# A change to a kernel

A Trainium2 kernel in raw Bass. Each change is traced through the code before it is run; then its result is given, and at the end why.

## The inputs

From the reference program:

~~~python
D_MODEL = 1024
BATCH = 1
SEQ = 512
DEPTH = 2
N_MIXERS = 2
SB_HEADS = 16
SB_HEAD_DIM = D_MODEL // SB_HEADS
Q_BLOCK = 128
HG_EXPAND = 128
HG_HEADS = D_MODEL // HG_EXPAND
HG_KEY_DIM = HG_EXPAND
HG_VAL_DIM = D_MODEL // HG_HEADS
HG_CHUNK = 64
D_FF = 4 * D_MODEL
N_SB = (DEPTH + N_MIXERS - 1) // N_MIXERS
N_HG = DEPTH // N_MIXERS
EPS = 1e-6
CHUNK = 64
CONV_K = 4
GLA_HEADS = 4
GLA_DK = 64
GLA_DV = 128
GLA_QK = GLA_HEADS * GLA_DK
GLA_WIDTH = GLA_HEADS * GLA_DV
GLA_GATE_RANK = 16
GLA_GATE_TEMP = 16.0
DIFF_HEADS = 4
DIFF_DH = 64
DIFF_DV = 2 * DIFF_DH
DIFF_QK = DIFF_HEADS * 2 * DIFF_DH
DIFF_WIDTH = DIFF_HEADS * DIFF_DV
MIX_WIDTH = GLA_WIDTH + DIFF_WIDTH
GLA_CONV_WIDTH = 2 * GLA_QK + GLA_WIDTH
SPLIT_SIZES = (GLA_QK, GLA_QK, GLA_WIDTH, GLA_GATE_RANK, GLA_WIDTH,
               DIFF_QK, DIFF_QK, DIFF_WIDTH, DIFF_WIDTH)
IN_WIDTH = 2 * GLA_QK + 2 * GLA_WIDTH + GLA_GATE_RANK + 2 * DIFF_QK + 2 * DIFF_WIDTH
_drawn_inputs = setup_inputs
def setup_inputs(seed=0):
    out = dict(first_inputs(seed))
    for name, value in second_inputs(seed + 1).items():
        if name != "x":
            out[name + "_2"] = value
    return out
def setup_inputs(seed=0):
    import zlib
    import numpy as np
    out = dict(_drawn_inputs(seed))
    spreads = {}
    factors = {'norm_gains': 2.988,
     'sb_q_gain': 8.0,
     'sb_k_gain': 8.0,
     'hg_norm_gain': 8.0,
     'b_ada_2': 3.701,
     'norm_g_2': 8.0,
     'w_gk_2': 3.286,
     'b_gk_2': 8.0,
     'gla_norm_g_2': 8.0,
     'qn_g_2': 8.0,
     'kn_g_2': 8.0,
     'lam_q1_2': 8.0,
     'lam_k1_2': 8.0,
     'lam_q2_2': 6.952,
     'lam_k2_2': 8.0,
     'diff_norm_g_2': 8.0}
    for name, (base, spread) in spreads.items():
        noise = np.random.default_rng([zlib.crc32(name.encode()), seed]).standard_normal(out[name].shape)
        drawn = base * np.exp(spread * noise) if base else spread * noise
        out[name] = __import__('jax').numpy.asarray(drawn.astype(out[name].dtype))
    for name, factor in factors.items():
        out[name] = (out[name] * factor).astype(out[name].dtype)
    return out
~~~

## The kernel

This version passes the check below. Parts that the changes do not touch are left out, as marked.

~~~python
import math
from contextlib import ExitStack
import numpy as np
import concourse.bass as bass
from concourse import mybir
P = 128
SEQ = 512
D_MODEL = 1024
KT = D_MODEL // P
ST = SEQ // P
D_FF = 4 * D_MODEL
FH = D_FF // 2 // P
# ... lines 13 to 18 stand in the diff
CHUNK = 64
NCH = SEQ // CHUNK
DIFF_HEADS = 4
GLA_PAIRS = 2
# ... lines 23 to 31 left out
T_ATT = 0
T_ATT_O = T_ATT + 3 * PAIRS
# ... lines 34 to 43 left out
GLA_Q, GLA_K, GLA_V, GLA_R, GLA_Z, DIFF_Q, DIFF_K, DIFF_V, DIFF_Z = 0, 256, 512, 1024, 1040, 1552, 2064, 2576, 3088
B2_COLUMNS = [GLA_R]
for _p in range(GLA_PAIRS):
    B2_COLUMNS += [GLA_Q + P * _p, GLA_K + P * _p, GLA_V + 2 * P * _p, GLA_V + 2 * P * _p + P, GLA_Z + 2 * P * _p,
# ... lines 48 to 56 stand in the diff
    at, n = {}, 0
    for name, width in [("ng00", KT), ("ng01", KT), ("ng10", KT), ("ng11", KT), ("qg", 1), ("kg", 1), ("hgg", 1),
                        ("c", KT)]:
        at[name] = n
# ... lines 61 to 68 left out
class At:
    def __init__(self, rep, j=None, body=0):
        if isinstance(j, int):
            rep, j = rep + j * body, None
        self.rep, self.j, self.body = rep, j, body
    def __add__(self, k):
        return At(self.rep + k, self.j, self.body)
    def of(self, mul, add=0):
        v = self.rep * mul + add
        return v if self.j is None else self.j * (self.body * mul) + v
# ... lines 79 to 81 left out
    def map(self, mul, add=0):
        return At(self.rep * mul + add, self.j, self.body * mul)
def build_program(nc, stream, ada_w, x_in, vecs_in, mats_in, lvmask_in, wgk_in, y_out):
    with ExitStack() as ctx:
        def sb(name, shape, dt):
            return ctx.enter_context(nc.sbuf_tensor(name, shape, dt))
        def psum(name, shape):
            return ctx.enter_context(nc.psum_tensor(name, shape, F32))
        def sem(name):
            return ctx.enter_context(nc.semaphore(name))
        x = sb("x", [P, KT, SEQ], F32)
        h_hi = sb("h_hi", [P, KT, SEQ], F32R)
        h_lo = sb("h_lo", [P, KT, SEQ], F32R)
        raw = sb("raw", [P, RAW, KT, P], F32)
        w_hi = sb("w_hi", [P, 2, KT, P], F32R)
        w_lo = sb("w_lo", [P, 2, KT, P], F32R)
        a_hi0 = sb("a_hi0", [P, KT, SEQ], F32R)
# ... lines 99 to 105 stand in the diff
        sml = sb("sml", [P, 64], F32)
        acc = sb("acc", [P, SEQ], F32)
        wgk = sb("wgk", [GATE_RANK, 2, 2 * P], F32)
        scr = sb("scr", [P, 17, SEQ], F32)
        with nc.sbuf_tensor("a_hi1", [P, KT, SEQ], F32R) as a_hi1, nc.sbuf_tensor("a_lo1", [P, KT, SEQ], F32R) as a_lo1:
            pass
        scr2 = sb("scr2", [P, 16, SEQ], F32)
        def a_hi(k):
            return a_hi0[:, k] if k < KT else a_hi1[:, k - KT]
# ... lines 115 to 124 stand in the diff
        whi_ready = sem("whi_ready")
        wlo_ready = sem("wlo_ready")
        tile_used = sem("tile_used")
        x_ready = sem("x_ready")
# ... lines 129 to 138 left out
        matr_ready = sem("matr_ready")
# ... lines 140 to 142 left out
        def ev(name):
            if name not in s:
                s[name] = sem(name)
            return s[name]
        def vec(name, k=0):
            return vecs[:, VC[name] + k:VC[name] + k + 1]
# ... lines 149 to 158 left out
        def split_hi(act, t):
            act.wait_ge(raw_in[raw_slot(t)], raw_count(t))
            if t.rep >= 2:
                act.wait_ge(tile_used, t.of(1, -1))
            nc.scalar.activation(w_hi[:, t.rep % 2], raw[:, raw_slot(t)], ACT.Copy).then_inc(whi_ready, 1)
        def split_lo(pool, t):
            pool.wait_ge(whi_ready, t.of(1, 1))
            nc.gpsimd.tensor_tensor(w_lo[:, t.rep % 2], raw[:, raw_slot(t)], w_hi[:, t.rep % 2].bitcast(F32),
                                    ALU.subtract).then_inc(wlo_ready, 1)
        def gemm(pe, t, o, rhs, kts, first, last, waits=None, free=None):
            pe.wait_ge(wlo_ready, t.of(1, 1))
            if free:
                pe.wait_ge(*free)
            bank = ps_g[o % 2]
            for n, (k, kk) in enumerate(kts):
                if waits is not None:
                    waits(pe, k)
                hi, lo = rhs(k)
                for m, (w, r) in enumerate([(w_hi, hi), (w_hi, lo), (w_lo, hi)]):
                    ins = nc.tensor.matmul(bank[:], w[:, t.rep % 2, kk], r, start=(first and n == 0 and m == 0),
                                           stop=(last and n == len(kts) - 1 and m == 2))
            if kts[-1][1] == KT - 1:
                ins.then_inc(tile_used, 1)
        def h_rhs(k):
# ... lines 183 to 185 left out
        ALL = [(k, k) for k in range(KT)]
        H1, H2 = ALL[:KT // 2], ALL[KT // 2:]
        def absolute(dst, src):
            return nc.vector.tensor_scalar(dst.bitcast(I32), src.bitcast(I32), 0x7FFFFFFF, None, ALU.bitwise_and)
# ... lines 190 to 230 left out
        def lo_part(dve, n, k, shift):
            dve.wait_ge(hhi_ready, KT * n + k + 1)
            hi = h_hi[:, k].bitcast(F32)
            nc.vector.scalar_tensor_tensor(h_lo[:, k], tmp_x[k % 2], shift(k), hi, ALU.add,
                                           ALU.subtract).then_inc(h_ready, 1)
# ... lines 236 to 238 left out
        def resid_dve(dve, t, d, r, q, gate=None, squares=True, down=False, nxt=None):
            dve.wait_ge(tile_used, t.of(1, 1))
            xd, bank = x[:, d.v], ps_g[(d if down else t).rep % 2][:]
            if down:
                dve.wait_ge(x_ready, r.v)
                nc.vector.tensor_tensor(tmp_x[0], bank, rstd_x, ALU.mult).then_inc(scaled, 1)
                dve.wait_ge(scaled, r.of(1, 1 - (KT if r.rep < 3 * KT else 2 * KT)))
                nc.vector.tensor_tensor(xd, tmp_x[0], xd, ALU.add).then_inc(x_ready, 1)
            elif gate is None:
                nc.vector.tensor_tensor(xd, bank, xd, ALU.add).then_inc(x_ready, 1)
            else:
                nc.vector.scalar_tensor_tensor(xd, bank, gate(d), xd, ALU.mult, ALU.add).then_inc(x_ready, 1)
# ... lines 251 to 254 left out
        def sum_dve(dve, q):
            dve.wait_ge(xsq_ready, q.of(1, 1))
            dve.wait_ge(acc_ready, q.v)
            nc.vector.tensor_tensor(acc[:], acc[:], xsq[q.rep % 2], ALU.add).then_inc(acc_ready, 1)
# ... lines 259 to 265 left out
        def prologue_act(act):
            c3 = small[:, 16:24]
            act.wait_ge(matr_ready, 3)
            act.activation(c3, c3, ACT.Exp, scale=-1.0).then_inc(csil_act, 1)
            act.wait_ge(csil_act, 1)
# ... lines 271 to 276 stand in the diff
                self.sq_ready, self.stat_ready = sem(name + "_sq_ready"), sem(name + "_stat_ready")
                self.ln_done, self.rstd_ready = sem(name + "_ln_done"), sem(name + "_rstd_ready")
            def act_square(self, act, n, src):
                if n.rep:
                    act.wait_ge(self.stat_ready, n.v)
                act.activation(self.sq, src, ACT.Square).then_inc(self.sq_ready, 1)
            def pe_stat(self, pe, n):
                pe.wait_ge(self.sq_ready, n.of(1, 1))
                if n.rep:
                    pe.wait_ge(self.ln_done, n.v)
                nc.tensor.matmul(ps_s[:], mats[:, self.mat], self.sq, start=True,
                                 stop=True).then_inc(self.stat_ready, 1)
            def act_rstd(self, act, n, used, k):
                act.wait_ge(self.stat_ready, n.of(1, 1))
                if n.rep:
                    act.wait_ge(used, k)
                act.activation(self.rstd, ps_s[:], ACT.Ln, bias=small[:, 0:1],
                               scale=1.0 / self.width).then_inc(self.ln_done, 1)
# ... lines 295 to 314 stand in the diff
                self.abs_ready, self.exp_done = sem(name + "_abs_ready"), sem(name + "_exp_done")
                self.ln_ready, self.ready = sem(name + "_ln_ready"), sem(name + "_ready")
            def dve_abs(self, dve, n, src):
                if n.rep:
                    dve.wait_ge(self.ready, n.v)
                absolute(self.buf, src).then_inc(self.abs_ready, 1)
            def act(self, act, n):
                act.wait_ge(self.abs_ready, n.of(1, 1))
                act.activation(self.buf, self.buf, ACT.Exp, scale=-1.0).then_inc(self.exp_done, 1)
                act.wait_ge(self.exp_done, n.of(1, 1))
                act.activation(self.buf, self.buf, ACT.Ln, bias=1.0).then_inc(self.ln_ready, 1)
            def dve_min(self, dve, n, src, dst):
# ... lines 327 to 396 stand in the diff
            drain = a and not g
            def free(i):
# ... lines 399 to 456 stand in the diff
                    act.wait_ge(lam_dot, 1)
# ... lines 458 to 502 stand in the diff
            ins.then_inc(au_ready, 1)
        def att_qk_dve(dve, g, k, dst, gain):
            dve.wait_ge(att_unit.rstd_ready, g.of(2, k + 1))
# ... lines 506 to 540 stand in the diff
            with eng.Fori(0, (n - 4) // 2) as j:
                for k in range(2):
                    step(eng, At(k + 3, j, 2), At(k + 2, j, 2), At(k + 1, j, 2))
# ... lines 544 to 549 left out
        def out_begun_pe(pe, T, R, ready, kts):
            for d in range(2):
                gemm(pe, At(T + d), T + d, a_rhs, kts, False, True, ready)
            for d in range(2, KT):
                gemm(pe, At(T + d), T + d, a_rhs, ALL, True, True, None, (x_ready, R + d - 1))
# ... lines 555 to 561 left out
        def out_pool(pool, T, last=False):
# ... lines 563 to 632 left out
        def ffn_act(act, m, T, n, R, Q, nxt=None):
            for half in range(2):
                for quarter in (2 * half, 2 * half + 1):
                    dst = a_hi0 if quarter % 2 == 0 else a_hi1
# ... lines 637 to 677 left out
        def ffn_dve(dve, m, T, n, R, Q, nxt=None):
            dve.wait_ge(nrstd_ready, n + 1)
            clear_acc(dve, n)
            for half in range(2):
                for quarter in (2 * half, 2 * half + 1):
                    hi, lo = (a_hi0, a_lo0) if quarter % 2 == 0 else (a_hi1, a_lo1)
                    for j in quarter_loop(dve, m, quarter):
                        for k in range(4):
# ... lines 686 to 695 left out
                            nc.vector.tensor_tensor(lo[:, at], s_b[k % 2], hi[:, at].bitcast(F32),
                                                    ALU.subtract).then_inc(a_ready, 1)
# ... lines 698 to 702 left out
            nc.vector.tensor_tensor(mod[:, m], ps_t[:, 0:MOD_TILES], vecs[:, VC[f"b_ada{m}"]:VC[f"b_ada{m}"] + MOD_TILES],
                                    ALU.add).then_inc(mod_ready, 1)
            dve.wait_ge(mod_ready, 2 * m + 1)
            g = vecs[:, VC[f"norm_g{m}"]:VC[f"norm_g{m}"] + KT]
            nc.vector.scalar_tensor_tensor(mod[:, m, KT:2 * KT], mod[:, m, KT:2 * KT], 1.0, g, ALU.add,
                                           ALU.mult).then_inc(mod_ready, 1)
            dve.wait_ge(mod_ready, 2 * m + 2)
        kk, bb, hv, qq, sg = ([scr[:, 2 * i + k] for k in range(2)] for i in range(5))
        ls_b, lf_b, u1_b, hsq_b, hrstd_b, u0_b = (scr[:, 10 + i] for i in range(6))
        u_b, kf_b, ot_b = [u0_b, u1_b], u0_b, hsq_b
# ... lines 713 to 719 stand in the diff
        hd_ready, he_ready, hqk_ready, hlev_ready, hsel_done = (ev("hd_ready"), ev("he_ready"), ev("hqk_ready"),
                                                                ev("hlev_ready"), ev("hsel_done"))
# ... lines 722 to 729 stand in the diff
            if n == 0:
                pe.wait_ge(hk_ready, a.of(1, 1))
                pe.wait_ge(hq_ready, a.of(1, 1))
# ... lines 733 to 742 left out
            for i in range(ST):
# ... lines 744 to 748 left out
                ins = nc.tensor.matmul(out, k[:, ts], rhs, start=True, stop=True)
            ins.then_inc(hlev_ready, 1)
        def hg_inter_pe(pe, a):
            def part(bank, col, k, j):
# ... lines 753 to 758 left out
            part(2, 3, kv_b[:, 0:P], 2).then_inc(hinter_ready, 1)
            pe.wait_ge(hsel_done, a.of(NL, 7))
            part(0, 0, kv_b[:, P:2 * P], 3)
            part(0, 1, kv_b[:, 2 * P:3 * P], 3).then_inc(hinter_ready, 1)
        INTER = {(0, 1): 0, (1, 2): 1, (2, 3): 2, (0, 2): 3, (1, 3): 4, (0, 3): 5}
        def hg_pv_pe(pe, a):
            pe.wait_ge(hsel_done, a.of(8, 8))
            pe.wait_ge(hsi_ready, a.of(2, 2))
            pe.wait_ge(h_turn.done, a.of(1, 1))
            pe.wait_ge(hot_ready, a.v)
            for i in range(ST):
                for j in range(i, ST):
                    s = sd_b[:, P * i:P * i + P] if i == j else si_b[:, P * INTER[i, j]:P * INTER[i, j] + P]
                    ins = nc.tensor.matmul(ps_o[:, P * j:P * j + P], hv[a.rep % 2][:, P * i:P * i + P], s,
# ... lines 773 to 775 left out
        def hg_pe(pe, g, a, b):
# ... lines 777 to 779 left out
            drain = a and not g
# ... lines 781 to 821 left out
        def hg_front_act(act, g, part):
# ... lines 823 to 830 left out
            else:
                n = g.map(3, part - 1)
                dst, done = (qq[par], hqe_ready) if part == 2 else (sg[par], hsg_ready)
# ... lines 834 to 869 left out
        def hg_front_dve(dve, g, part, stage=0):
# ... lines 871 to 1021 left out
        FIRST_TILE = {it: 1 + 6 * it[1] if it[0] == "gla" else 1 + 6 * GLA_PAIRS + 4 * it[1] for it in ITEMS}
# ... lines 1023 to 1036 left out
        BACK = {("gla", "gla"): {0: [("decay",)], 1: [("decay2",)], 2: [("turn", 0)], 4: [("turn", 1)],
# ... lines 1038 to 1049 left out
        def schedule():
# ... lines 1051 to 1053 left out
            for it in ITEMS + [None]:
# ... lines 1055 to 1062 left out
                if before:
                    back = BACK[before[0], it[0] if it else "diff"]
# ... lines 1065 to 1089 left out
        def parity(it):
            return ITEMS.index(it) % 2
        res = [[scr[:, 6 * i + k] for k in range(6)] for i in range(2)]
        cv_b, bls_b, gx_b, glr_b = [scr[:, 12], scr[:, 13]], scr[:, 14], scr[:, 15], scr[:, 16]
        gb_b = [scr2[:, 0], scr2[:, 1]]
        bsq_b, brstd_b, bot_b, bvT_b = (scr2[:, 2 + i] for i in range(4))
        dec_b, ktok_b, vtok_b = scr2[:, 6], scr2[:, 7], [scr2[:, 8], scr2[:, 9]]
# ... lines 1097 to 1103 stand in the diff
                                                                ev("cv_done"), ev("dv_ready"))
        glr_ready, gate_ready, gx_ready, gb_ready = ev("glr_ready"), ev("gate_ready"), ev("gx_ready"), ev("gb_ready")
        gdec_ready, gdec_exp, gdec_end, gk_ready = ev("gdec_ready"), ev("gdec_exp"), ev("gdec_end"), ev("gk_ready")
        gu_ready, gs_ready, go_ready = ev("gu_ready"), ev("gs_ready"), ev("go_ready")
        ds_ready, dmask_ready, dmax_ready, dneg_ready, dexp_ready = (ev("ds_ready"), ev("dmask_ready"),
                                                                     ev("dmax_ready"), ev("dneg_ready"), ev("dexp_ready"))
# ... lines 1110 to 1139 left out
        def b2_pe(pe, l):
            T = T_B2 + l * B2_TILES
            for s in STEPS:
# ... lines 1143 to 1154 left out
                elif s[0] == "out":
                    d, k0, k1 = s[1:]
# ... lines 1157 to 1166 left out
                elif s[0] == "turn":
                    src = {"k": res[parity(it)][1], 0: res[parity(it)][2], 1: res[parity(it)][3], "v": bvT_b}[s[1]]
# ... lines 1169 to 1177 left out
                    for i in range(ST):
                        ts = slice(P * i, P * i + P)
                        ins = nc.tensor.transpose(ps_t[:, ts], src[:, ts], mats[:, M_ID])
                    ins.then_inc(b_turn.turned, 1)
                elif s[0] == "update":
                    pe.wait_ge(b_turn.done, nth(TURNS, ("k", it), l).v + 1)
                    for c in range(NCH):
                        r = slice(CHUNK * (c % 2), CHUNK * (c % 2) + CHUNK)
                        for m in range(2):
                            ins = nc.tensor.matmul(
# ... lines 1188 to 1190 left out
                                skip_group_check=True)
                    ins.then_inc(gu_ready, 1)
                elif s[0] == "read":
# ... lines 1194 to 1197 left out
                    for m in range(2):
                        r = slice(DH * m, DH * m + DH)
                        for c in range(NCH):
                            cs = slice(CHUNK * c, CHUNK * c + CHUNK)
                            ins = nc.tensor.matmul((ps_o if m == 0 else ps_z[2])[:, cs], st_b[r, P * c:P * c + P],
# ... lines 1203 to 1212 left out
                elif s[0] == "attn":
# ... lines 1214 to 1216 left out
                    for i in range(j + 1):
                        ts = slice(P * i, P * i + P)
                        ins = nc.tensor.transpose(ps_z[2][:, ts], p_b[j % 2][0][:, ts], mats[:, M_ID])
# ... lines 1220 to 1227 left out
        def b2_act(act, l):
            T = T_B2 + l * B2_TILES
# ... lines 1230 to 1307 left out
        def b2_dve(dve, l):
            T = T_B2 + l * B2_TILES
            for s in STEPS:
# ... lines 1311 to 1344 left out
                elif s[0] == "stat":
                    n = nth(STATS, s[1:], l).v
                    src = stat_src(s[1], it, l)[0]
# ... lines 1348 to 1367 left out
                elif s[0] == "turn":
                    dst = {"k": ktok_b, 0: vtok_b[0], 1: vtok_b[1], "v": res[parity(it)][2]}[s[1]]
# ... lines 1370 to 1420 left out
        def b2_pool(pool, l):
            T = T_B2 + l * B2_TILES
            for s in STEPS:
# ... lines 1424 to 1427 left out
                elif s[0] == "decay":
# ... lines 1429 to 1432 left out
                    nc.gpsimd.tensor_tensor(blocks(dec_b, CHUNK), g,
                                            g[:, :, CHUNK - 1:CHUNK].to_broadcast([P, NCH, CHUNK]),
                                            ALU.subtract).then_inc(gdec_ready, 1)
# ... lines 1436 to 1439 left out
        def _(sp):
# ... lines 1441 to 1446 left out
            sp.dma_start(mats[:], mats_in.rearrange("p (m f) -> p m f", f=P)).then_inc(mats_in_sem, 16)
# ... lines 1448 to 1464 left out
                sp.wait_ge(x_ready, UPDATES - KT + k + 1)
                sp.dma_start(y_out[k], x[:, k]).then_inc(y_done, 16)
            sp.wait_ge(y_done, 16 * KT)
# ... lines 1468 to 1474 stand in the diff
            ffn_pe(pe, 1, T_MLP1, 3, 4 * KT, 4 * KT)
            for l in range(2):
                norm_pe(pe, 4 + l)
                b2_pe(pe, l)
                out_begun_pe(pe, T_B2 + l * B2_TILES + B2_TILES - KT, (6 + l) * KT,
                             lambda e, k: e.wait_ge(bolo_ready, (l + 1) * N_BACK), ALL[KT - 1:])
# ... lines 1481 to 1503 left out
        def _(dve):
            nc.vector.memset(acc[:], 0.0).then_inc(acc_zero, 1)
            nc.vector.memset(small[:, 0:1], EPS).then_inc(matr_ready, 1)
            dve.wait_ge(vecs_in_sem, 16)
            nc.vector.tensor_scalar(small[:, 1:2], vec("kg"), float(DH) ** -0.5, None, ALU.mult).then_inc(matr_ready, 1)
            c = vecs[:, VC["c"]:VC["c"] + KT]
            absolute(small[:, 16:24], c).then_inc(matr_ready, 1)
            for l in range(2):
# ... lines 1512 to 1515 left out
                nc.vector.tensor_tensor(sml[:, 52 + 2 * l:54 + 2 * l], q, k, ALU.mult).then_inc(matr_ready, 1)
            dve.wait_ge(csil_act, 2)
            nc.vector.scalar_tensor_tensor(small[:, 24:32], c, 0.0, small[:, 16:24], ALU.min,
                                           ALU.subtract).then_inc(csil_dve, 1)
            dve.wait_ge(acc_zero, 1)
            for k in range(KT):
# ... lines 1522 to 1528 stand in the diff
            dve.wait_ge(csil_act, 4)
            for l in range(2):
                nc.vector.tensor_scalar(sml[:, 60:61], sml[:, 56 + 2 * l:57 + 2 * l], LAM_INIT[l], None,
                                        ALU.add).then_inc(lam_ready, 1)
                dve.wait_ge(lam_ready, 2 * l + 1)
                nc.vector.tensor_tensor(sml[:, 48 + l:49 + l], sml[:, 57 + 2 * l:58 + 2 * l], sml[:, 60:61],
                                        ALU.subtract).then_inc(lam_ready, 1)
# ... lines 1536 to 1541 left out
            nc.vector.memset(scr2[:, 4:9], 0.0).then_inc(hzero, 1)
# ... lines 1543 to 1564 left out
def lay_out(np, a):
# ... lines 1566 to 1568 left out
    def ffn(w1, w2):
        out = []
        for half in range(2):
            out.append(tiles(w1, [half * FH * P + P * i for i in range(FH)]))
            rows = w2[half * FH * P:(half + 1) * FH * P]
# ... lines 1574 to 1586 left out
    def col(v):
# ... lines 1588 to 1593 left out
    for l in range(2):
        lam = np.stack([a[f"lam_{n}_2"][l] for n in ("q1", "k1", "q2", "k2")], 1)
        vecs += [col(a["norm_g_2"][l]), col(a["b_ada_2"][l]),
                 np.concatenate([col(a["conv_w_2"][l, j]) for j in range(4)], 1), col(a["b_gk_2"][l]),
                 col(a["gla_norm_g_2"][l]), twice(a["qn_g_2"][l]), twice(a["kn_g_2"][l]), col(a["diff_norm_g_2"][l]),
# ... lines 1599 to 1605 stand in the diff
    wgk = a["w_gk_2"].transpose(1, 0, 2)
    names = ["weights", "ada_weights", "x_tiles", "vectors", "squares", "level_masks", "gate_weights"]
    parts = [stream, ada, a["x"][0].T.reshape(KT, P, SEQ), vecs, mats, lvmask, wgk]
    return {n: np.ascontiguousarray(v) for n, v in zip(names, parts)}
# ... lines 1610 to 1624 left out
~~~

## The check

Each version is built for the chip and then run in the instruction-level simulator with its race detector on. The run must end, and the outputs must be finite and agree with the reference within bounds. A version can fail by a data race, a semaphore race, a deadlock, NaN or inf, wrong values, a read of memory that it has not written, or a refusal by the build. The simulator fills memory that was never written with NaN and refuses most reads of bytes that still belong to an earlier tile.

## Change 1, to the kernel above

~~~diff
--- before.py
+++ after.py
@@ -13,6 +13,7 @@
 EPS = 1e-6
 LAM_INIT = [0.8 - 0.6 * math.exp(-0.3 * l) for l in range(2)]
 NEG = -1e30
+FAR = 1e30
 DH = 64
 PAIRS = D_MODEL // P
 HG_HEADS = D_MODEL // P
@@ -48,9 +49,8 @@
                    GLA_Z + 2 * P * _p + P]
 for _h in range(DIFF_HEADS):
     B2_COLUMNS += [m + P * _h for m in (DIFF_Q, DIFF_K, DIFF_V, DIFF_Z)]
-M_ONES, M_HEADS, M_ID, M_NEGTRI, M_NEGONE, M_MASK = range(6)
-R_ID, R_NEGTRI, R_NEGONE, R_MASK = range(4)
-N_MATS = 6
+M_ONES, M_HEADS, M_ID, M_KEEP = range(4)
+N_MATS = M_KEEP + ST
 LEVELS = [64, 32, 16, 8, 4, 2, 1]
 NL = len(LEVELS) + 1
 def vector_columns():
@@ -99,7 +99,6 @@
         a_lo0 = sb("a_lo0", [P, KT, SEQ], F32R)
         vecs = sb("vecs", [P, NVEC], F32)
         mats = sb("mats", [P, N_MATS, P], F32)
-        mats_r = sb("mats_r", [P, 4, P], F32R)
         lvmask = sb("lvmask", [P, NL, P], I32)
         mod = sb("mod", [P, 2, MOD_TILES], F32)
         small = sb("small", [P, 32], F32)
@@ -115,10 +114,10 @@
         def a_lo(k):
             return a_lo0[:, k] if k < KT else a_lo1[:, k - KT]
         ps_g = [psum(f"ps_g{i}", [P, SEQ]) for i in range(2)]
-        ps_z = [psum(f"ps_z{i}", [P, SEQ]) for i in range(3)]
+        ps_zt = ctx.enter_context(nc.psum_tensor("ps_zt", [P, 4, SEQ], F32))
+        ps_z, ps_t = [ps_zt[:, i] for i in range(3)], ps_zt[:, 3]
         ps_o = psum("ps_o", [P, SEQ])
         ps_s = psum("ps_s", [P, SEQ])
-        ps_t = psum("ps_t", [P, SEQ])
         vecs_in_sem, mats_in_sem, late_in = sem("vecs_in_sem"), sem("mats_in_sem"), sem("late_in")
         x_in_sem = [sem(f"x_in{k}") for k in range(KT)]
         raw_in = [sem(f"raw_in{i}") for i in range(RAW)]
@@ -271,6 +270,8 @@
             act.activation(c3, c3, ACT.Ln, bias=1.0).then_inc(csil_act, 1)
             act.wait_ge(csil_dve, 1)
             act.activation(c3, small[:, 24:32], ACT.Exp).then_inc(csil_act, 1)
+        def blocks(ap, n):
+            return ap.rearrange("p (b n) -> p b n", n=n)
         class Unit:
             def __init__(self, name, mat, width, sq, rstd):
                 self.mat, self.width, self.sq, self.rstd = mat, width, sq, rstd
@@ -295,20 +296,23 @@
                 act.wait_ge(self.ln_done, n.of(1, 1))
                 act.activation(self.rstd, self.rstd, ACT.Exp, scale=-0.5).then_inc(self.rstd_ready, 1)
         class Turn:
-            def __init__(self, name):
+            def __init__(self, name, bank):
+                self.bank = bank
                 self.src_ready, self.turned, self.done = (sem(name + "_src_ready"), sem(name + "_turned"),
                                                           sem(name + "_done"))
-            def pe(self, pe, n, src, ready=None):
+            def pe(self, pe, n, src, ready=None, free=None):
                 pe.wait_ge(*(ready or (self.src_ready, n.of(1, 1))))
                 if n.rep:
                     pe.wait_ge(self.done, n.v)
+                if free:
+                    pe.wait_ge(*free)
                 for i in range(ST):
-                    ins = nc.tensor.transpose(ps_t[:, i * P:(i + 1) * P], src[:, i * P:(i + 1) * P],
+                    ins = nc.tensor.transpose(self.bank[:, i * P:(i + 1) * P], src[:, i * P:(i + 1) * P],
                                               mats[:, M_ID])
                 ins.then_inc(self.turned, 1)
             def dve(self, dve, n, dst):
                 dve.wait_ge(self.turned, n.of(1, 1))
-                nc.vector.tensor_copy(dst, ps_t[:]).then_inc(self.done, 1)
+                nc.vector.tensor_copy(dst, self.bank[:]).then_inc(self.done, 1)
         class LogSig:
             def __init__(self, name, buf):
                 self.buf = buf
@@ -327,70 +331,52 @@
                 dve.wait_ge(self.ln_ready, n.of(1, 1))
                 return nc.vector.scalar_tensor_tensor(dst, src, 0.0, self.buf, ALU.min,
                                                       ALU.subtract).then_inc(self.ready, 1)
-        Z_AT = [(0, 0), (1, 0), (2, 0), (1, 384)]
-        Z_W = [512, 512, 256]
-        DIAG = [[0], [0, 384], [0]]
         qn, kn, vtok = [scr[:, 0], scr[:, 1]], [scr[:, 2], scr[:, 3]], [scr[:, 4], scr[:, 5]]
         sq_b, rstd_b, vT_b = scr[:, 6], scr[:, 7], scr[:, 8]
-        e_b = [scr[:, 9 + c, 0:Z_W[c]] for c in range(3)]
-        sp_b = [scr2[:, 3 + c, 0:Z_W[c]] for c in range(3)]
-        w_b = [scr2[:, 11 + c, 0:Z_W[c]] for c in range(3)]
-        sp_hi = [a_hi1[:, c, 0:Z_W[c]] for c in range(3)]
-        sp_lo = [a_lo1[:, c, 0:Z_W[c]] for c in range(3)]
+        wt_b = scr2[:, 0:8].rearrange("p (h i) t -> p h i t", h=2)
+        e_b = [scr2[:, 8 + 2 * j:10 + 2 * j] for j in range(ST)]
+        z_bank = [ps_zt[:, 0:2], ps_zt[:, 2:4]]
+        Z_SIDE = [0, 1, 1, 0]
+        Z_ORDER = [3, 2, 0, 1]
         att_unit = Unit("att", M_HEADS, DH, sq_b, rstd_b)
-        att_turn = Turn("att_v")
+        att_turn = Turn("att_v", ps_o)
         au_ready = ev("au_ready")
         qk_ready, z_ready, abs_ready, e_done, l_ready = (ev("qk_ready"), ev("z_ready"), ev("abs_ready"),
                                                          ev("e_done"), ev("l_ready"))
-        sp_done, sphi_ready, splo_ready = ev("sp_done"), ev("sphi_ready"), ev("splo_ready")
-        tri_ready, wexp_ready, pv_ready = ev("tri_ready"), ev("wexp_ready"), ev("pv_ready")
+        sp_ready, sum_ready, arg_ready, wexp_ready = ev("sp_ready"), ev("sum_ready"), ev("arg_ready"), ev("wexp_ready")
+        wt_turned, wt_first, wt_second, pv_ready = ev("wt_turned"), ev("wt_first"), ev("wt_second"), ev("pv_ready")
         ohi_ready, olo_ready = ev("ohi_ready"), ev("olo_ready")
-        def att_z(pe, a, h):
-            H = a.map(2, h)
-            pe.wait_ge(qk_ready, a.of(2, 2))
-            if H.rep:
-                pe.wait_ge(wexp_ready, H.of(3))
-            rows = slice(DH * h, DH * h + DH)
-            for i in (0, 1, 3, 2):
-                c, col = Z_AT[i]
-                w = SEQ - P * i
-                nc.tensor.matmul(ps_z[c][:, col:col + w], kn[a.rep % 2][rows, P * i:P * i + P],
-                                 qn[a.rep % 2][rows, P * i:SEQ], start=(i != 3), stop=False, skip_group_check=True)
-                ins = nc.tensor.matmul(ps_z[c][:, col:col + P], mats_r[:, R_ID], mats_r[:, R_MASK], start=False,
-                                       stop=False, skip_group_check=True)
-                if i != 1:
-                    ins.then_inc(z_ready, 1)
-        def att_tri(pe, a, h):
-            H = a.map(2, h)
-            def add(i, j, last=False):
-                (ci, coli), (cj, colj) = Z_AT[i], Z_AT[j]
-                w, col = SEQ - P * j, coli + P * (j - i)
-                for n, part in enumerate((sp_hi, sp_lo)):
-                    ins = nc.tensor.matmul(ps_z[ci][:, col:col + w], mats_r[:, R_NEGTRI if i == j else R_NEGONE],
-                                           part[cj][:, colj:colj + w], start=False, stop=last and n == 1,
+        def unit(a, j, add=0):
+            return a.of(ST, Z_ORDER.index(j) + add)
+        def att_z(pe, a, j):
+            w = P * (j + 1)
+            if Z_ORDER.index(j) == 0:
+                pe.wait_ge(qk_ready, a.of(2, 2))
+            if Z_ORDER.index(j) >= 2 or a.rep:
+                pe.wait_ge(wt_second, unit(a, j, -1))
+                pe.wait_ge(wt_first, unit(a, j, -1))
+            for h in range(2):
+                rows = slice(DH * h, DH * h + DH)
+                ins = nc.tensor.matmul(z_bank[Z_SIDE[j]][:, h, 0:w], qn[a.rep % 2][rows, P * j:P * j + P],
+                                       kn[a.rep % 2][rows, 0:w], start=True, stop=True)
+            ins.then_inc(z_ready, 1)
+        def att_wt(pe, a, j):
+            pe.wait_ge(wexp_ready, unit(a, j, 1))
+            for h in range(2):
+                for i in range(j + 1):
+                    ins = nc.tensor.transpose(z_bank[Z_SIDE[j]][:, h, P * i:P * i + P], e_b[j][:, h, P * i:P * i + P],
+                                              mats[:, M_ID])
+            ins.then_inc(wt_turned, 1)
+        def att_pv(pe, b):
+            pe.wait_ge(wt_second, b.of(ST, ST))
+            pe.wait_ge(wt_first, b.of(ST, ST))
+            pe.wait_ge(att_turn.done, b.of(1, 1))
+            for i in range(ST):
+                for h in range(2):
+                    ins = nc.tensor.matmul(ps_o[DH * h:DH * h + DH, P * i:SEQ],
+                                           vtok[b.rep % 2][:, P * i + DH * h:P * i + DH * h + DH],
+                                           wt_b[:, h, i, P * i:SEQ], start=(i == 0), stop=(i == ST - 1),
                                            skip_group_check=True)
-                return ins
-            pe.wait_ge(splo_ready, H.of(3, 1))
-            add(0, 0)
-            pe.wait_ge(splo_ready, H.of(3, 2))
-            for i, j in ((0, 1), (0, 3), (1, 1), (1, 3), (3, 3)):
-                add(i, j)
-            pe.wait_ge(splo_ready, H.of(3, 3))
-            add(0, 2, True).then_inc(tri_ready, 1)
-            add(1, 2, True).then_inc(tri_ready, 1)
-            add(2, 2)
-            add(2, 3, True).then_inc(tri_ready, 1)
-        def att_pv(pe, a, h):
-            H = a.map(2, h)
-            pe.wait_ge(wexp_ready, H.of(3, 3))
-            pe.wait_ge(att_turn.done, a.of(1, 1))
-            if H.rep:
-                pe.wait_ge(olo_ready, H.v)
-            for i in range(ST):
-                c, col = Z_AT[i]
-                w = SEQ - P * i
-                ins = nc.tensor.matmul(ps_o[:, P * i:SEQ], vtok[a.rep % 2][:, P * i:P * i + P],
-                                       w_b[c][:, col:col + w], start=(i == 0), stop=(i == ST - 1))
             ins.then_inc(pv_ready, 1)
         def att_pe(pe, g, a, b):
             t = g.map(3, T_ATT) if g else None
@@ -399,58 +385,72 @@
                 return (au_ready, t.of(1, i - 1)) if t.rep + i >= 2 else None
             def out(d, k0, k1):
                 gemm(pe, At(T_ATT_O + d), T_ATT_O + d, a_rhs, ALL[k0:k1], k0 == 0, False,
-                     lambda e, k: e.wait_ge(olo_ready, 2 * k + 2), (au_ready, 3 * PAIRS - 1 + d) if k0 == 0 else None)
+                     lambda e, k: e.wait_ge(olo_ready, k + 1), (au_ready, 3 * PAIRS - 1 + d) if k0 == 0 else None)
             waits = h_waits(0) if g and g.rep == 0 else None
+            if a: att_z(pe, a, 3)
             if g: gemm(pe, t, t.rep, h_rhs, H1, True, False, waits, free(0))
             if drain: out(0, 0, 3)
-            if a: att_z(pe, a, 0)
-            if b: att_pv(pe, b, 1)
-            if b and not a:
-                out(0, 6, 7)
-                out(1, 6, 7)
+            if b: att_wt(pe, b, 1)
             if g: gemm(pe, t, t.rep, h_rhs, H2, False, True, waits)
+            if drain: out(0, 3, 6)
+            if a: att_z(pe, a, 2)
+            if b: att_pv(pe, b)
             if waits:
                 norm_pe(pe, 0)
                 nc.tensor.matmul(ps_t[:, 0:4], mats[:, M_ONES], sml[:, 52:56], start=True, stop=True
                                  ).then_inc(lam_dot, 1)
-            if drain: out(0, 3, 6)
-            if a: att_turn.pe(pe, a, vT_b, (au_ready, a.of(3, 3)))
             if g: gemm(pe, t + 1, t.rep + 1, h_rhs, H1, True, False, waits, free(1))
             if drain: out(1, 0, 3)
-            if a: att_tri(pe, a, 0)
+            if a: att_wt(pe, a, 3)
             if g: att_unit.pe_stat(pe, g.map(2))
             if g: gemm(pe, t + 1, t.rep + 1, h_rhs, H2, False, True)
             if drain: out(1, 3, 6)
+            if a: att_wt(pe, a, 2)
+            if a: att_z(pe, a, 0)
+            if a: att_turn.pe(pe, a, vT_b, (au_ready, a.of(3, 3)), (olo_ready, a.v) if a.rep else None)
+            if g: gemm(pe, t + 2, t.rep, h_rhs, H1, True, False, None, free(2))
+            if drain: out(0, 6, 7)
+            if g: att_unit.pe_stat(pe, g.map(2, 1))
             if a: att_z(pe, a, 1)
-            if a: att_pv(pe, a, 0)
-            if g: gemm(pe, t + 2, t.rep, h_rhs, ALL, True, True, None, free(2))
-            if g: att_unit.pe_stat(pe, g.map(2, 1))
-            if a: att_tri(pe, a, 1)
-        def att_softplus_act(act, a, h):
-            H = a.map(2, h)
-            for c in range(3):
-                act.wait_ge(abs_ready, H.of(3, c + 1))
-                act.activation(e_b[c], e_b[c], ACT.Exp, scale=-1.0).then_inc(e_done, 1)
-                act.wait_ge(e_done, H.of(3, c + 1))
-                act.activation(e_b[c], e_b[c], ACT.Ln, bias=1.0).then_inc(l_ready, 1)
-        def att_wexp_act(act, a, h):
-            H = a.map(2, h)
-            if H.rep:
-                act.wait_ge(pv_ready, H.v)
-            for c in range(3):
-                act.wait_ge(tri_ready, H.of(3, c + 1))
-                act.activation(w_b[c], ps_z[c][:, 0:Z_W[c]], ACT.Exp).then_inc(wexp_ready, 1)
-        def att_ohi_act(act, a, h):
-            rows = slice(DH * h, DH * h + DH)
-            act.wait_ge(pv_ready, a.of(2, h + 1))
-            act.activation(a_hi0[rows, a.v], ps_o[rows, :], ACT.Copy).then_inc(ohi_ready, 1)
+            if drain: out(1, 6, 7)
+            if a: att_wt(pe, a, 0)
+            if g: gemm(pe, t + 2, t.rep, h_rhs, H2, False, True)
+        def att_abs_act(act, a, j):
+            w = P * (j + 1)
+            act.wait_ge(z_ready, unit(a, j, 1))
+            if a.rep:
+                act.wait_ge(wt_turned, unit(a, j, 1 - ST))
+            act.activation(e_b[j][:, :, 0:w], z_bank[Z_SIDE[j]][:, :, 0:w], ACT.Abs).then_inc(abs_ready, 1)
+        def att_log_act(act, a, j):
+            e = e_b[j][:, :, 0:P * (j + 1)]
+            act.wait_ge(abs_ready, unit(a, j, 1))
+            act.activation(e, e, ACT.Exp, scale=-1.0).then_inc(e_done, 1)
+            act.wait_ge(e_done, unit(a, j, 1))
+            act.activation(e, e, ACT.Ln, bias=1.0).then_inc(l_ready, 1)
+        def att_wexp_act(act, a, j):
+            e = e_b[j][:, :, 0:P * (j + 1)]
+            act.wait_ge(arg_ready, unit(a, j, 1))
+            act.activation(e, e, ACT.Exp).then_inc(wexp_ready, 1)
+        def att_first_act(act, a, j):
+            act.wait_ge(wt_turned, unit(a, j, 1))
+            act.wait_ge(pv_ready, a.v)
+            act.activation(wt_b[:, 0, 0:j + 1, P * j:P * j + P],
+                           blocks(z_bank[Z_SIDE[j]][:, 0, 0:P * (j + 1)], P), ACT.Copy).then_inc(wt_first, 1)
+        def att_ohi_act(act, b):
+            act.wait_ge(pv_ready, b.of(1, 1))
+            act.activation(a_hi0[:, b.v], ps_o[:], ACT.Copy).then_inc(ohi_ready, 1)
         def att_act(act, g, a, b):
             t = g.map(3, T_ATT) if g else None
+            if b: att_wexp_act(act, b, 1)
+            if a: att_abs_act(act, a, 3)
             if g: split_hi(act, t + 1)
             elif a: split_hi(act, At(T_ATT_O + 1))
-            if a: att_softplus_act(act, a, 0)
-            if b: att_ohi_act(act, b, 1)
-            if g: split_hi(act, t + 2)
+            if a: att_log_act(act, a, 3)
+            if b: att_first_act(act, b, 1)
+            if a: att_abs_act(act, a, 2)
+            if a: att_log_act(act, a, 2)
+            if a: att_wexp_act(act, a, 3)
+            if b: att_ohi_act(act, b)
             if g:
                 if g.rep == 0:
                     rstd_act(act, 0)
@@ -458,45 +458,50 @@
                     act.activation(sml[:, 56:60], ps_t[:, 0:4], ACT.Exp).then_inc(csil_act, 1)
                 act.wait_ge(au_ready, t.of(1, 1))
                 att_unit.act_square(act, g.map(2), qn[g.rep % 2])
-            if a: att_wexp_act(act, a, 0)
+                split_hi(act, t + 2)
+            if a: att_first_act(act, a, 3)
+            if a: att_wexp_act(act, a, 2)
             if g: att_unit.act_rstd(act, g.map(2), qk_ready, g.of(2))
-            if g: split_hi(act, t + 3)
             if g:
                 act.wait_ge(au_ready, t.of(1, 2))
                 att_unit.act_square(act, g.map(2, 1), kn[g.rep % 2])
-            if a: att_softplus_act(act, a, 1)
-            if a: att_ohi_act(act, a, 0)
+            if a: att_first_act(act, a, 2)
+            if a: att_abs_act(act, a, 0)
+            if a: att_log_act(act, a, 0)
+            if g: split_hi(act, t + 3)
+            if a: att_wexp_act(act, a, 0)
+            if a: att_first_act(act, a, 0)
             if g: att_unit.act_rstd(act, g.map(2, 1), qk_ready, g.of(2, 1))
-            if a: att_wexp_act(act, a, 1)
-        def att_abs_dve(dve, a, h):
-            H = a.map(2, h)
-            if H.rep:
-                dve.wait_ge(sp_done, H.of(3))
-            for c in range(3):
-                dve.wait_ge(z_ready, H.of(3, c + 1))
-                absolute(e_b[c], ps_z[c][:, 0:Z_W[c]]).then_inc(abs_ready, 1)
-        def att_sp_dve(dve, a, h):
-            H = a.map(2, h)
-            if H.rep:
-                dve.wait_ge(splo_ready, H.of(3))
-                dve.wait_ge(tri_ready, H.of(3))
-            for c in range(3):
-                dve.wait_ge(l_ready, H.of(3, c + 1))
-                nc.vector.scalar_tensor_tensor(sp_b[c], ps_z[c][:, 0:Z_W[c]], 0.0, e_b[c], ALU.max,
-                                               ALU.add).then_inc(sp_done, 1)
-                dve.wait_ge(sp_done, H.of(3, c + 1))
-                nc.vector.tensor_copy(sp_hi[c], sp_b[c]).then_inc(sphi_ready, 1)
-        def att_olo_dve(dve, a, h):
-            rows = slice(DH * h, DH * h + DH)
-            dve.wait_ge(ohi_ready, a.of(2, h + 1))
-            nc.vector.tensor_tensor(a_lo0[rows, a.v], ps_o[rows, :], a_hi0[rows, a.v].bitcast(F32),
+            if a: att_abs_act(act, a, 1)
+            if a: att_log_act(act, a, 1)
+        def att_unit_dve(dve, a, j):
+            w = P * (j + 1)
+            z, e = z_bank[Z_SIDE[j]][:, :, 0:w], e_b[j]
+            dve.wait_ge(l_ready, unit(a, j, 1))
+            nc.vector.scalar_tensor_tensor(e[:, :, 0:w], z, 0.0, e[:, :, 0:w], ALU.max,
+                                           ALU.add).then_inc(sp_ready, 1)
+            dve.wait_ge(sp_ready, unit(a, j, 1))
+            keep = mats[:, M_KEEP:M_KEEP + ST].rearrange("p i t -> p (i t)")[:, SEQ - w:SEQ]
+            for h in range(2):
+                back = e[:, h, 0:w][:, ::-1]
+                nc.vector.tensor_tensor_scan(back, keep[:, ::-1], back, FAR, ALU.mult, ALU.add).then_inc(sum_ready, 1)
+            dve.wait_ge(sum_ready, a.of(2 * ST, 2 * Z_ORDER.index(j) + 2))
+            nc.vector.tensor_tensor(e[:, :, 0:w], z, e[:, :, 0:w], ALU.subtract).then_inc(arg_ready, 1)
+        def att_second_dve(dve, a, j):
+            dve.wait_ge(wt_turned, unit(a, j, 1))
+            dve.wait_ge(pv_ready, a.v)
+            nc.vector.tensor_copy(wt_b[:, 1, 0:j + 1, P * j:P * j + P],
+                                  blocks(z_bank[Z_SIDE[j]][:, 1, 0:P * (j + 1)], P)).then_inc(wt_second, 1)
+        def att_olo_dve(dve, b):
+            dve.wait_ge(ohi_ready, b.of(1, 1))
+            nc.vector.tensor_tensor(a_lo0[:, b.v], ps_o[:], a_hi0[:, b.v].bitcast(F32),
                                     ALU.subtract).then_inc(olo_ready, 1)
         def att_u_dve(dve, g, i, dst):
             t = g.map(3, i)
             dve.wait_ge(tile_used, t.of(1, 1))
             dve.wait_ge(nrstd_ready, 1)
             if g.rep >= 2 and i < 2:
-                dve.wait_ge(z_ready, g.of(6, -6))
+                dve.wait_ge(z_ready, g.of(ST, -ST))
             if g.rep >= 1 and i == 2:
                 dve.wait_ge(att_turn.turned, g.v)
             ins = nc.vector.tensor_tensor(dst, ps_g[t.rep % 2][:], rstd_x, ALU.mult)
@@ -506,35 +511,30 @@
             dve.wait_ge(au_ready, g.of(3, k + 1))
             nc.vector.scalar_tensor_tensor(dst, dst, gain, rstd_b, ALU.mult, ALU.mult).then_inc(qk_ready, 1)
         def att_dve(dve, g, a, b):
-            if a: att_abs_dve(dve, a, 0)
-            if a: att_sp_dve(dve, a, 0)
-            if b: att_olo_dve(dve, b, 1)
+            if a: att_u_dve(dve, a, 2, vT_b)
+            if b: att_second_dve(dve, b, 1)
+            if a: att_unit_dve(dve, a, 3)
+            if g: att_u_dve(dve, g, 0, qn[g.rep % 2])
+            if a: att_unit_dve(dve, a, 2)
+            if a: att_second_dve(dve, a, 3)
+            if b: att_olo_dve(dve, b)
+            if g: att_u_dve(dve, g, 1, kn[g.rep % 2])
+            if g: att_qk_dve(dve, g, 0, qn[g.rep % 2], vec("qg"))
+            if a: att_second_dve(dve, a, 2)
             if a:
                 if a.rep >= 2:
-                    dve.wait_ge(pv_ready, a.of(2, -2))
+                    dve.wait_ge(pv_ready, a.of(1, -1))
                 att_turn.dve(dve, a, vtok[a.rep % 2])
-            if g: att_u_dve(dve, g, 0, qn[g.rep % 2])
-            if g: att_u_dve(dve, g, 1, kn[g.rep % 2])
-            if a: att_abs_dve(dve, a, 1)
-            if g: att_qk_dve(dve, g, 0, qn[g.rep % 2], vec("qg"))
-            if a: att_sp_dve(dve, a, 1)
-            if a: att_olo_dve(dve, a, 0)
+            if a: att_unit_dve(dve, a, 0)
+            if a: att_second_dve(dve, a, 0)
             if g: att_qk_dve(dve, g, 1, kn[g.rep % 2], small[:, 1:2])
-            if g: att_u_dve(dve, g, 2, vT_b)
-        def att_splo_pool(pool, a, h):
-            H = a.map(2, h)
-            for c in range(3):
-                pool.wait_ge(sphi_ready, H.of(3, c + 1))
-                nc.gpsimd.tensor_tensor(sp_lo[c], sp_b[c], sp_hi[c].bitcast(F32),
-                                        ALU.subtract).then_inc(splo_ready, 1)
+            if a: att_unit_dve(dve, a, 1)
         def att_pool(pool, g, a, b):
             t = g.map(3, T_ATT) if g else None
-            if g: split_lo(pool, t + 1)
+            if g:
+                for i in range(3):
+                    split_lo(pool, t + (i + 1))
             elif a: split_lo(pool, At(T_ATT_O + 1))
-            if a: att_splo_pool(pool, a, 0)
-            if g: split_lo(pool, t + 2)
-            if g: split_lo(pool, t + 3)
-            if a: att_splo_pool(pool, a, 1)
         def pipelined(eng, step, n):
             for i in range(3):
                 step(eng, At(i), At(i - 1) if i else None, At(i - 2) if i > 1 else None)
@@ -713,7 +713,7 @@
         d_b, e2_b, qp_b, kp_b = ([scr2[:, 2 * i + k] for k in range(2)] for i in range(4))
         sd_b, si_b = scr2[:, 8], scr2[:, 9:11].rearrange("p a s -> p (a s)")
         eb_b, kle_b, qr_b, kl_b, kv_b = (scr2[:, 11 + i] for i in range(5))
-        h_ls, h_turn, h_unit = LogSig("h_ls", ls_b), Turn("h_v"), Unit("h_unit", M_ONES, P, hsq_b, hrstd_b)
+        h_ls, h_turn, h_unit = LogSig("h_ls", ls_b), Turn("h_v", ps_t), Unit("h_unit", M_ONES, P, hsq_b, hrstd_b)
         hu_ready = ev("hu_ready")
         hkf_ready, hk_ready, hb_ready = ev("hkf_ready"), ev("hk_ready"), ev("hb_ready")
         hqe_ready, hq_ready, hsg_ready = ev("hqe_ready"), ev("hq_ready"), ev("hsg_ready")
@@ -722,8 +722,6 @@
         heb_ready, hqr_ready, hinter_ready, hsi_ready = ev("heb_ready"), ev("hqr_ready"), ev("hinter_ready"), ev("hsi_ready")
         hpv_ready, hot_ready, hog_ready, hohi_ready, holo_ready, hzero = (
             ev("hpv_ready"), ev("hot_ready"), ev("hog_ready"), ev("hohi_ready"), ev("holo_ready"), ev("hzero"))
-        def blocks(ap, n):
-            return ap.rearrange("p (b n) -> p b n", n=n)
         ORDER_HG = [NL - 1] + list(range(NL - 1))
         def hg_level_pe(pe, a, n):
             l = ORDER_HG[n]
@@ -1097,7 +1095,7 @@
         st_b = scr2[:, 10:12].rearrange("p a s -> p (a s)")
         at_b = scr2[:, 6:10]
         p_b = [[scr2[:, 10 + 2 * j + m] for m in range(2)] for j in range(2)]
-        b_ls, b_turn = LogSig("b_ls", bls_b), Turn("b_turn")
+        b_ls, b_turn = LogSig("b_ls", bls_b), Turn("b_turn", ps_t)
         b_unit = Unit("b_unit", M_HEADS, DH, bsq_b, brstd_b)
         cv_first = ev("cv_first")
         bstd_used, bexp_ready, bres_ready, cv_done, dv_ready = (ev("bstd_used"), ev("bexp_ready"), ev("bres_ready"),
@@ -1468,7 +1466,7 @@
         @block.tensor
         def _(pe):
             pipelined(pe, att_pe, PAIRS)
-            out_begun_pe(pe, T_ATT_O, 0, lambda e, k: e.wait_ge(olo_ready, 2 * PAIRS), ALL[KT - 1:])
+            out_begun_pe(pe, T_ATT_O, 0, lambda e, k: e.wait_ge(olo_ready, PAIRS), ALL[KT - 1:])
             ffn_pe(pe, 0, T_MLP0, 1, KT, 2 * KT)
             pipelined(pe, hg_pe, HG_HEADS)
             out_begun_pe(pe, T_HG_O, 3 * KT, lambda e, k: e.wait_ge(holo_ready, k + 1), ALL[KT - 1:])
@@ -1522,7 +1520,6 @@
                 early_lo(dve, 0, k, GAIN[0])
                 sum_dve(dve, At(k))
             dve.wait_ge(mats_in_sem, 16)
-            nc.vector.tensor_copy(mats_r[:], mats[:, M_ID:M_ID + 4]).then_inc(matr_ready, 1)
             clear_acc(dve, 0)
             dve.wait_ge(csil_act, 3)
             nc.vector.tensor_tensor(csil, c, small[:, 16:24], ALU.mult).then_inc(csil_dve, 1)
@@ -1599,7 +1596,8 @@
                  np.concatenate([lam, np.zeros_like(lam)])]
     vecs = np.concatenate(vecs, 1)
     r, c = np.arange(P)[:, None], np.arange(P)[None, :]
-    mats = np.stack([r == r + 0 * c, r // DH == c // DH, r == c, -1.0 * (r >= c), -1.0 * (r == r + 0 * c), NEG * (r >= c)],
+    keep = [P * i + c != SEQ - P - 1 + r for i in range(ST)]
+    mats = np.stack([r == r + 0 * c, r // DH == c // DH, r == c] + keep,
                     1).astype(np.float32).reshape(P, N_MATS * P)
     masks = [(r // (2 * n) == c // (2 * n)) & (r // n % 2 == 0) & (c // n % 2 == 1) for n in LEVELS] + [r == c]
     lvmask = np.stack(masks, 1).astype(np.int32).reshape(P, NL * P)
~~~

### Trace

1. Hunks in order.
 - New `FAR`. `mats` has 7 slabs instead of 6 (ones, heads, identity, four `keep`). `mats_r` is removed.
 - `ps_z0..2` and `ps_t` become four slices of one `ps_zt`.
 - `blocks` moves earlier. `Turn` takes a bank and an optional `free` wait.
 - The attention core is rewritten: queries are rows, there are four units j per pair in order 3, 2, 0, 1, a reversed scan replaces the triangle matmuls, and transposes feed `wt_b`.
 - PE, ACT, DVE and Pool schedules are reordered. `olo_ready` and `pv_ready` count once per pair.
 - The h and b turns keep `ps_t`. The out-projection waits are rescaled. The `mats_r` copy and its `matr_ready` increment go. `keep` is built on the host.

2. Space. PSUM holds `ps_g` 2 banks, `ps_zt` 4, `ps_o` 1 and `ps_s` 1, which is 8 of 8. SBUF loses 2048 bytes per partition for `mats_r` and gains 512 for a slab. `scr2` has 16 slabs: `wt_b` takes 0 to 7 and `e_b` 8 to 15, with j=3 at 14:16, so they are disjoint. `a_hi1` and `a_lo1` alias `scr2`, and the attention no longer uses them.

3. Is the mask right? `keep` is zero where the flat index equals 383+r. Unit j slices `[SEQ-w:SEQ]` with w=128(j+1), so the local zero is at 128j-1+r, the key just before query t=128j+r.
 Scanning from the right, the state starts at 1e30 and stays there for keys s >= t. At s=t-1 it becomes 0*1e30 + sp, then it accumulates. `arg_ready` data is z minus that sum, which is z minus the sum of softplus over s..t-1, the same value as the old NEGTRI/NEGONE form. Masked keys give exp(-1e30)=0. For j=0, r=0 the zero falls at flat index 383, outside 384:512, so the row is all masked, as the old `r >= c` diagonal mask made it. The product 0*1e30 is finite, so no NaN arises.

4. Does `wt_b` hold every byte that `att_pv` reads? Unit j transposes key blocks i=0..j and writes `wt_b[:, h, 0:j+1, P*j:P*j+P]`. Row i is read at columns `P*i:SEQ`, that is j=i..3, all written. `start=(i == 0)` covers all 512 columns on partitions 64h..64h+63. The Trainium skill states that the flag clears one bank over the written quadrants, so h=1 on quadrants 2 and 3 leaves the h=0 bits alone. Later i accumulate on subsets.

5. z-bank reuse. Sides for sequence indices 0,1,2,3 (j=3,2,0,1) are 0,1,0,1, so index n reuses the side of n-2. The wait is 4a+n-1 on both `wt_first` and `wt_second`. For a=0, n=2 that is 1, covering n=0. For a=1, n=0 it is 3, covering unit 2 of pair 0. For a=7, n=3 it is 30, covering units 0..29, and 29 is the one needed. Both counters advance in index order, since each queue issues b's j=1 and then 3, 2, 0.

6. Can two engines meet in one z bank? ACT `Abs` waits `z_ready`; DVE reads after `l_ready`, which follows the abs; PE transposes wait `wexp_ready`, which follows the last DVE read. Then ACT copies slice 0 and DVE slice 1, which are different banks. Each bank is therefore handed over by a semaphore.

7. Buffer reuse. `e_b[j]` is rewritten after `wt_turned` 4a+n-3, exactly the previous pair's transpose of that j. `wt_b` writers wait `pv_ready` >= a. `qn` and `kn` wait `z_ready` 4(g-1), covering pairs up to g-2. `vtok` waits `pv_ready` a-1, also covering up to a-2. `vT_b` waits `turned` >= a.

8. `ps_o` now carries both turn and PV. The turn waits `olo_ready >= a`, so the previous output has been read by ACT and then by DVE. `att_pv` waits `att_turn.done` b+1, so the turn copy is finished. The chain closes for pair 0 (no output yet) and pair 7.

9. Does the new order deadlock? A middle trip with g, a, b:
 - ACT exp(b,1) needs the scan that ends DVE's previous trip. PE z(a,3) needs the previous `qk_ready`.
 - PE wt(b,1) follows exp(b,1). ACT first(b,1) and DVE second(b,1) release z(a,2).
 - DVE unit(a,3) follows log(a,3), then exp(a,3). PV(b), ohi and olo follow.
 - wt(a,3) waits exp(a,3) and the g tile t+1, whose `free` is au 3g, given by DVE's opening V step. ACT square0 waits u(g,0), which sits before unit(a,2).
 - z(a,0) needs first and second of a,3, both issued earlier. turn(a) needs olo(b). DVE then runs turn and unit(a,0); exp(a,0) releases wt(a,0) and second(a,0).
 - `pe_stat` 1 waits ln 0 and square 1, both earlier on ACT. z(a,1) needs counts 4a+2.
 No cycle appears.

10. Ends of the loop. Trip 0 has g only; `lam_dot` writes `ps_t`, later half of z side 1. z(0,2) comes after `qk_ready` 2, whose rstd follows the lam read on ACT's strict FIFO. In the drain trip, out(0) and out(1) on k=6 wait olo 7, given by b=6 in that trip before PE needs it. `free` values 23 and 24 are reached by tiles 22 and 23. The last trip gives olo 8, which `out_begun_pe` awaits.

11. The removed `matr_ready` increment: the printed wait is for 3, met by the first three incs. Any wait for a larger total would be in left-out lines. DVE keeps `mats_in_sem` ahead of its `keep` reads. Whether left-out lines name a removed `M_` constant is not shown.

12. Operands. The scan runs on SBUF fp32 with its output exactly over its second input, backwards with unit step; both inputs span all partitions. The Trainium skill does not say that negative steps are refused, and its VectorE page counts step -1 among packed forms. ACT and DVE write fp32 only, and each matmul output stays in one bank.

13. No fault follows from the printed lines. The riskiest new access is PV sharing `ps_o` with the V turn, closed by `(olo_ready, a.v)` and `att_turn.done, b.of(1, 1)`. What remains open is the reversed scan's acceptance and left-out uses of removed names. A pass is forecast.

Verdict before the run: it passes the check (chance of passing: 77 in 100).

### Result

The version passed the check. It also gave the right result on a Trainium2 chip.

## Why change 1 passed

A near version failed with a data race:

~~~text
PsumBankConflict: PSUM bank conflict (core 0): DVE READ(ps_zt) and the earlier Activation READ(ps_zt) both use PSUM bank 2, partitions 0-31, and nothing orders them: the earlier instruction is Activation instruction #43 and engine DVE is only synchronized with Activation instructions through #40.
Prior Instruction I-7634 : ACT Activation wait:S[pv_ready]>=0 out=[dt.float32@scr2_set+384:[[8192, 128], [2048, 2], [512, 3], [1, 128]]] in=[dt.float32@ps_zt_set:[[2048, 128], [512, 2], [1, 384]], 0, 1, 0] func=ActivationFunctionType.Copy  update:S[wt_past]++1
[cut]
~~~

From that version to this one (the hunks that bear on the fault; 11 others are left out):

~~~diff
--- before.py
+++ after.py
@@ -353,7 +354,6 @@
                 pe.wait_ge(qk_ready, a.of(2, 2))
             if Z_ORDER.index(j) >= 2 or a.rep:
-                pe.wait_ge(wt_diag, unit(a, j, -1))
-                pe.wait_ge(wt_past, past_copies(a, {3: 0, 2: 1, 0: 3, 1: 2}[j]) if j in (0, 1) else
-                           past_copies(a + -1, {3: 0, 2: 1}[j]))
+                pe.wait_ge(wt_second, unit(a, j, -1))
+                pe.wait_ge(wt_first, unit(a, j, -1))
             for h in range(2):
                 rows = slice(DH * h, DH * h + DH)
@@ -369,6 +369,6 @@
             ins.then_inc(wt_turned, 1)
         def att_pv(pe, b):
-            pe.wait_ge(wt_diag, b.of(ST, ST))
-            pe.wait_ge(wt_past, b.of(ST - 1, ST - 1))
+            pe.wait_ge(wt_second, b.of(ST, ST))
+            pe.wait_ge(wt_first, b.of(ST, ST))
             pe.wait_ge(att_turn.done, b.of(1, 1))
             for i in range(ST):
@@ -432,9 +432,9 @@
             act.wait_ge(arg_ready, unit(a, j, 1))
             act.activation(e, e, ACT.Exp).then_inc(wexp_ready, 1)
-        def att_past_act(act, a, j):
+        def att_first_act(act, a, j):
             act.wait_ge(wt_turned, unit(a, j, 1))
             act.wait_ge(pv_ready, a.v)
-            src = z_bank[Z_SIDE[j]][:, :, 0:P * j].rearrange("p h (i t) -> p h i t", t=P)
-            act.activation(wt_b[:, :, 0:j, P * j:P * j + P], src, ACT.Copy).then_inc(wt_past, 1)
+            act.activation(wt_b[:, 0, 0:j + 1, P * j:P * j + P],
+                           blocks(z_bank[Z_SIDE[j]][:, 0, 0:P * (j + 1)], P), ACT.Copy).then_inc(wt_first, 1)
         def att_ohi_act(act, b):
             act.wait_ge(pv_ready, b.of(1, 1))
@@ -484,12 +485,12 @@
             for h in range(2):
                 back = e[:, h, 0:w][:, ::-1]
-                nc.vector.tensor_tensor_scan(back, keep[:, ::-1], back, 0.0, ALU.mult, ALU.add).then_inc(sum_ready, 1)
+                nc.vector.tensor_tensor_scan(back, keep[:, ::-1], back, FAR, ALU.mult, ALU.add).then_inc(sum_ready, 1)
             dve.wait_ge(sum_ready, a.of(2 * ST, 2 * Z_ORDER.index(j) + 2))
             nc.vector.tensor_tensor(e[:, :, 0:w], z, e[:, :, 0:w], ALU.subtract).then_inc(arg_ready, 1)
-        def att_diag_dve(dve, a, j):
+        def att_second_dve(dve, a, j):
             dve.wait_ge(wt_turned, unit(a, j, 1))
             dve.wait_ge(pv_ready, a.v)
-            nc.vector.tensor_tensor(wt_b[:, :, j, P * j:P * j + P], z_bank[Z_SIDE[j]][:, :, P * j:P * j + P],
-                                    mats[:, M_PAST].unsqueeze(1).to_broadcast([P, 2, P]), ALU.mult).then_inc(wt_diag, 1)
+            nc.vector.tensor_copy(wt_b[:, 1, 0:j + 1, P * j:P * j + P],
+                                  blocks(z_bank[Z_SIDE[j]][:, 1, 0:P * (j + 1)], P)).then_inc(wt_second, 1)
         def att_olo_dve(dve, b):
             dve.wait_ge(ohi_ready, b.of(1, 1))
~~~

The easiest place to break is the copy of the turned weights out of `ps_zt`, which ACT and DVE do with no wait between them. Both wait only `wt_turned` and `pv_ready`, so they may run together.

Now `att_first_act` reads `z_bank[Z_SIDE[j]][:, 0, ...]` and `att_second_dve` reads `z_bank[Z_SIDE[j]][:, 1, ...]`. Each slice is `SEQ` fp32, 2 KiB, one bank. The two engines therefore sit in different banks, which the Trainium skill (PSUM page) says run clean. It also says that two reads by different engines in one bank and quadrant collide, even at disjoint columns; the message applies that rule.

In the near version ACT read both heads, `[:, :, 0:P * j]`, and DVE the diagonal block of both heads. The message's ACT instruction reads `[512, 2], [1, 384]` at `pv_ready>=0`: `att_past_act` for j=3, pair 0. The DVE reader is not printed; it is likely `att_diag_dve` for the same unit.

The split by head is possible because the scan now starts from `FAR`: keys at or after the query get weight 0, so DVE no longer multiplies the diagonal by `M_PAST`.

Bank reuse stays safe because `att_z` waits for both `wt_second` and `wt_first`; `att_pv` reads `wt_b` only after all four of each.

The trace in hindsight. Step 6 decided it: it put ACT on slice 0 and DVE on slice 1, "which are different banks". Step 5's counts recompute: for pair 7, index 3, the wait is 30, and unit 29 is the one needed. Step 3's mask index also holds: 383+r less 384-128j gives 128j-1+r.

Step 12 is false in "ACT and DVE write fp32 only": `att_ohi_act` writes `a_hi0` and `att_olo_dve` writes `a_lo0`, both F32R.

The pass settles the open doubts of steps 11 and 13: the build took the reversed scan, and no left-out line needed a removed name or the lost `matr_ready` increment. The separate chip run gave the right result too. Step 11 could not be closed from the printed lines.

To carry over. When ACT and VectorE share the emptying of a PSUM tile with no wait between them, check that their parts lie in different banks or quadrants, since disjoint columns of one bank and quadrant still conflict, reads against reads included.
